# A change to a kernel

A Trainium2 kernel in raw Bass. Each change is traced through the code before it is run; then its result is given, and at the end why.

## The inputs

From the reference program:

~~~python
D_MODEL = 1024
BATCH = 1
SEQ = 512
DEPTH = 2
GLA_HEADS = 4
GLA_DK = 64
GLA_DV = 128
GLA_RANK = 16
GLA_TAU = 16.0
GLA_CHUNK = 64
DIFF_HEADS = 4
DIFF_DH = 64
DIFF_DV = 2 * DIFF_DH
Q_BLOCK = 128
A_QK = GLA_HEADS * GLA_DK
A_V = GLA_HEADS * GLA_DV
B_QK = DIFF_HEADS * 2 * DIFF_DH
B_V = DIFF_HEADS * DIFF_DV
EVEN_IN = 2 * A_QK + 2 * A_V + GLA_RANK + 2 * B_QK + B_V
EVEN_MIX = A_V + B_V
DIL_PATTERNS = ((128, 1), (512, 4), (2048, 16))
DIL_GROUPS = 3
DIL_HEADS = 4
DIL_DH = 128
ODD_IN = DIL_GROUPS * 3 * DIL_HEADS * DIL_DH
ODD_MIX = DIL_HEADS * DIL_DH
D_FF = 2816
CONV_W = 3
EPS = 1e-6
N_EVEN = (DEPTH + 1) // 2
N_ODD = DEPTH // 2
GRID_W = 64
CTX_LEN = 256
HEAD_DIM = 64
ATTN_WIDTH = D_MODEL // 2
N_Q_HEADS = ATTN_WIDTH // HEAD_DIM
N_KV_HEADS = 2
Q_GROUP = N_Q_HEADS // N_KV_HEADS
KV_WIDTH = N_KV_HEADS * HEAD_DIM
ATTN_SCALE = HEAD_DIM ** -0.5
ROPE_THETA = 10000.0
POOL_WINDOWS = (2, 4, 8, 16)
POOL_WIDTH = D_MODEL - ATTN_WIDTH
CHUNK = 128
N_MOD = 9
def setup_inputs(seed=0):
    out = dict(first_inputs(seed))
    for name, value in second_inputs(seed + 1).items():
        if name != "x":
            out[name + "_2"] = value
    return out
def setup_inputs(seed=0):
    import zlib
    import numpy as np
    out = dict(_drawn_inputs(seed))
    spreads = {}
    factors = {'norm_ffn': 2.999,
     'ev_b_a': 2.961,
     'ev_gla_gain': 6.311,
     'ev_dq_gain': 4.566,
     'ev_dk_gain': 4.969,
     'ev_lq1': 6.184,
     'ev_lk1': 8.0,
     'ev_diff_gain': 4.793,
     'od_q_gain': 8.0,
     'od_k_gain': 8.0,
     'ffn_conv_b': 6.192,
     'ctx_2': 8.0,
     'c_ctx_2': 4.253,
     'b_mod_2': 5.589,
     'norm_g_2': 3.245,
     'qk_norm_g_2': 8.0,
     'pool_scale_2': 8.0,
     'v_norm_g_2': 21.575,
     'b_sp_2': 31.081,
     'ev_lq2': 8.0,
     'ev_lk2': 8.0}
    for name, (base, spread) in spreads.items():
        noise = np.random.default_rng([zlib.crc32(name.encode()), seed]).standard_normal(out[name].shape)
        drawn = base * np.exp(spread * noise) if base else spread * noise
        out[name] = __import__('jax').numpy.asarray(drawn.astype(out[name].dtype))
    for name, factor in factors.items():
        out[name] = (out[name] * factor).astype(out[name].dtype)
    return out
~~~

## The kernel

This version passes the check below. Parts that the changes do not touch are left out, as marked.

~~~python
from contextlib import ExitStack
import numpy as np
import concourse.bass as bass
from concourse import mybir
F32 = mybir.dt.float32
F32R = mybir.dt.float32r
U32 = mybir.dt.uint32
ALU = mybir.AluOpType
ACT = mybir.ActivationFunctionType
AX_X = mybir.AxisListType.X
P = 128
D = 1024
DC = D // P
S = 512
TT = S // P
CTX = 256
FF = 2816
FC = FF // P
SLAB = 2048
WPOOL = 512
GROUPS = [(0, 8), (8, 16), (16, FC)]
EPS = 1e-6
N_MOD = 9
DIL = (1, 4, 16)
POOL_WINDOWS = (2, 4, 8, 16)
PLAN = {}
_n = 0
for _name, _k in [("even_in", 13), ("even_out", 4), ("conv0", 34), ("odd_in0", 9), ("odd_in1", 9), ("odd_out", 4),
                  ("conv1", 34), ("ctx_ffn", 34), ("ctx_kv", 1), ("ffn00", 34), ("a_in", 5),
                  ("a_out", 4), ("ffn01", 34), ("ffn10", 34), ("c_in", 8), ("c_out", 4), ("ffn11", 34)]:
    PLAN[_name] = (_n, _k)
    _n += _k
NSLAB = _n
ROUND = {}
for _name, _k in [("even", 1), ("conv0", 3), ("odd", 1), ("conv1", 3), ("ctx_ffn", 3), ("ffn00", 3), ("a", 1),
                  ("ffn01", 3), ("ffn10", 3), ("c", 1), ("ffn11", 3)]:
    for _j in range(_k):
        ROUND[_name, _j] = len(ROUND)
NORM = {n: i for i, n in enumerate(["mix0", "cffn0", "mix1", "cffn1", "ctx0", "m00", "ctx1", "m01", "m02", "m10",
                                    "m11", "m12"])}
NORM_ROUND = {"ctx0": None, "ctx1": ("ctx_ffn", 2), "mix0": None, "cffn0": ("even", 0), "mix1": ("conv0", 2),
              "cffn1": ("odd", 0), "m00": ("conv1", 2), "m01": ("ffn00", 2), "m02": ("a", 0), "m10": ("ffn01", 2),
              "m11": ("ffn10", 2), "m12": ("c", 0)}
RSTD_SLOT = {n: 1 if n == "m00" else 0 for n in NORM}
TOKENS = {n: CTX if n in ("ctx0", "ctx1") else S for n in NORM}
SPLIT = {}
_n = 0
for _name, _k in [("mix0", 8), ("even", 8), ("cffn0", 8), ("conv0", FC), ("mix1", 8), ("odd", 4), ("cffn1", 8),
                  ("conv1", FC), ("ctx0", 8), ("ctx_ffn", FC), ("ctx1", 8), ("m00", 8), ("ffn00", FC), ("m01", 8),
                  ("a", 8), ("m02", 8), ("ffn01", FC), ("m10", 8), ("ffn10", FC), ("m11", 8), ("c", 8), ("m12", 8),
                  ("ffn11", FC)]:
    SPLIT[_name] = (_n, _k)
    _n += _k
PC = {}
_n = 0
for _name, _k in [("eps", 1), ("norm_mix", 16), ("norm_ffn", 16), ("conv_w", 2 * 3 * 2 * FC), ("conv_b", 2 * 2 * FC),
                  ("norm_g", 48), ("b_mod", 144), ("b_a", 2), ("gla_gain", 1), ("dq_gain", 1), ("dk_gain", 1),
                  ("diff_gain", 1), ("lam4", 4), ("odq", 1), ("odk", 1), ("qkn", 2), ("pool_scale", 4),
                  ("v_norm", 8)]:
    PC[_name] = _n
    _n += _k
NPAR = _n
KC_IDENT, KC_M1024, KC_M128, KC_M64, KC_CAUSAL, KC_ONES = 0, 128, 256, 384, 512, 640
NKEEP = 768
KE_GLA, KE_SCAN, NEVEN = 0, 128, 640
KO_NEAR, KO_G1, KO_G2, NODD = 0, 2048, 2176, 2304
KA_ROT, KA_COS, KA_SIN, KA_CNT, NA = 0, 128, 640, 1152, 1152 + 2048
NEG = -1e30
SM_MAX, SM_SUM = 8, 12
LN_EXP_SET = 6
LAMBDA_INIT = 0.2
SILU_CH = {n: FC * i for i, n in enumerate(["conv0", "conv1", "ctx_ffn", "ffn00", "ffn01", "ffn10", "ffn11"])}
CONV_CH = {"conv0": 0, "conv1": FC}
MOD = {"conv0": (0, 0, 1, 0), "conv1": (0, FC, 1, 2 * FC), "ffn00": (0, 2 * FC, 2, 4 * FC),
       "ffn01": (0, 4 * FC, 2, 6 * FC), "ffn10": (16, 6 * FC, 2, 8 * FC)}
NBLOCK = 2 * N_MOD * DC
def build(nc, stream, mod_stream, c_rows, params, xT, ctxT, keep, k_even, k_odd, k_a, w_a2, pool_w, w_spT, b_sp, out):
    def ts(i, n):
        return bass.ts(i, n)
    with ExitStack() as es:
        def sb(name, shape, dt=F32):
            return es.enter_context(nc.sbuf_tensor(name, shape, dt))
        def sem(name):
            return es.enter_context(nc.semaphore(name))
        x = sb("x", [P, DC, S])
        h_hi = sb("h_hi", [P, DC, S], F32R)
        h_lo = sb("h_lo", [P, DC, S], F32R)
        raw = sb("raw", [P, 2, SLAB])
        whi = sb("whi", [P, 2, SLAB], F32R)
        wlo = sb("wlo", [P, 2, SLAB], F32R)
        stg = sb("stg", [P, 2, S])
        sq = sb("sq", [P, 2, S])
        rstd = sb("rstd", [P, 2, S])
        par = sb("par", [P, NPAR])
        kp = sb("kp", [P, NKEEP])
        modT = sb("modT", [P, 144, 2])
        modA = sb("modA", [P, 8, 8])
        gates = sb("gates", [P, 7, 8])
        kctx = sb("kctx", [P, CTX])
        vctx = sb("vctx", [P, 2, P])
        ident_r = sb("ident_r", [P, P], F32R)
        causal_r = sb("causal_r", [P, P], F32R)
        small = sb("small", [P, 64])
        crow = sb("crow", [P, 2, D])
        mraw = sb("mraw", [P, 2, D])
        ident = kp[:, KC_IDENT:KC_IDENT + P]
        causal = kp[:, KC_CAUSAL:KC_CAUSAL + P]
        ones = kp[:, KC_ONES:KC_ONES + P]
        mean_of = {D: kp[:, KC_M1024:KC_M1024 + P], 128: kp[:, KC_M128:KC_M128 + P], 64: kp[:, KC_M64:KC_M64 + P]}
        def scope(tensors):
            made = []
            with ExitStack() as own:
                for name, shape, *dt in tensors:
                    made.append(own.enter_context(nc.sbuf_tensor(name, shape, dt[0] if dt else F32)))
            return made
        mid_hi, mid_lo, sg, cg, cv = scope([
            ("mid_hi", [P, 2, 8, S], F32R), ("mid_lo", [P, 2, 8, S], F32R), ("sg", [P, 2, S]),
            ("cg", [P, 2, S]), ("cv", [P, 2, S])])
        _, cx = scope([("below_cx", [P, 34 * S]), ("cx", [P, DC, CTX])])
        res = {S: x, CTX: cx}
        (aq, ak, sag, bq, bk, av, bv, arT, wa2, ke, gt, decay, attm, gb, kk, kkT, gst) = scope([
            ("aq", [P, 2, S]), ("ak", [P, 2, S]), ("sag", [P, 4, S]), ("bq", [P, 4, S]), ("bk", [P, 4, S]),
            ("av", [P, TT, S]), ("bv", [P, TT, S]), ("arT", [16, S]), ("wa2", [16, 256]), ("ke", [P, NEVEN]),
            ("gt", [P, 4, S]), ("decay", [P, 2, 8]), ("attm", [P, 2, S]), ("gb", [P, 2, S]), ("kk", [P, 2, S]),
            ("kkT", [P, 2, S]), ("gst", [P, 2, 7, P])])
        _, *dtmp = scope([("below", [P, 24 * S + S + 256 + NEVEN + 4 * S + 16 + 2 * S]),
                          ("dP", [P, 2, 2 * S]), ("dW", [P, 2, S]), ("dWT", [P, 2, S])])
        oq, okk, ov, ko, ko_r, oP, oW, oWT, oo = scope([
            ("oq", [P, 6, S]), ("okk", [P, 6, S]), ("ov", [P, 3, TT, 256]), ("ko", [P, NODD]), ("ko_r", [P, NODD], F32R),
            ("oP", [P, 2, 768]), ("oW", [P, 2, 768]), ("oWT", [P, 2, 768]), ("oo", [P, 4, S])])
        qa, kall, vall, pp, pa, pb, pd, ka, wpool, rot, aP, aW, aWT = scope([
            ("qa", [P, 4, S]), ("kall", [P, CTX + S]), ("vall", [P, 6, P]), ("pp", [P, 4, 16 + S]),
            ("pa", [P, 16 + S]), ("pb", [P, 16 + S]), ("pd", [P, 4, S]), ("ka", [P, NA]), ("wpool", [P, 4, P]),
            ("rot", [P, 2, S]), ("aP", [P, 2, 768]), ("aW", [P, 2, 768]), ("aWT", [P, 2, 768])])
        u, vt, wsp, bsp, sv, vss = scope([
            ("u", [P, 8, S]), ("vt", [P, TT, D]), ("wsp", [P, 8, P]), ("bsp", [P, 8, P]), ("sv", [P, 2, S]),
            ("vss", [P, 16])])
        pairs = [es.enter_context(nc.psum_tensor(f"banks{i}", [P, 2, 512], F32)) for i in range(4)]
        flat = [p_[:].rearrange("p b n -> p (b n)") for p_ in pairs]
        bank = [pairs[i // 2][:, i % 2, :] for i in range(8)]
        acc = [[bank[0], bank[1]], [bank[2], bank[3]]]
        aux = bank[4:8]
        raw_loaded = [sem("raw_loaded0"), sem("raw_loaded1")]
        whi_done = sem("whi_done")
        wlo_done = sem("wlo_done")
        wlo_pool_done = sem("wlo_pool_done")
        slab_done = sem("slab_done")
        stg_ready = sem("stg_ready")
        hi_done = sem("hi_done")
        lo_done = sem("lo_done")
        x_written = sem("x_written")
        x_loaded = sem("x_loaded")
        par_loaded = sem("par_loaded")
        stage_loaded = sem("stage_loaded")
        sq_ready = sem("sq_ready")
        stat_done = sem("stat_done")
        rstd_ready = sem("rstd_ready")
        dve_step = sem("dve_step")
        act_step = sem("act_step")
        pool_step = sem("pool_step")
        tap_done = sem("tap_done")
        center_done = sem("center_done")
        silu_done = sem("silu_done")
        ctx_loaded = sem("ctx_loaded")
        mod_loaded = [sem("mod_loaded0"), sem("mod_loaded1")]
        mod_col = sem("mod_col")
        crow_loaded = sem("crow_loaded")
        crow_ready = sem("crow_ready")
        small_ready = sem("small_ready")
        masks_ready = sem("masks_ready")
        stored = sem("stored")
        def att_sems(n):
            return {k: sem(f"{n}_{k}") for k in ("scores", "negmax", "probs", "weights", "turned", "copied", "mixed",
                                                 "taken")}
        def hn_sems(n):
            return {k: sem(f"{n}_{k}") for k in ("sq", "stat", "rstd", "out")}
        sem_diff, sem_odd, sem_a = att_sems("diff"), att_sems("odd"), att_sems("rope")
        hn = hn_sems("hn")
        HN = {}
        n = 0
        for name, k in [("qk", 8), ("gla", 4), ("diff", 4), ("odd0", 12), ("odd1", 12), ("a", 5), ("ctx", 1)]:
            HN[name] = (n, k)
            n += k
        gla = {k: sem(f"gla_{k}") for k in ("la", "abs", "b", "eb", "kk", "turned", "copied", "kv", "state", "att",
                                            "masked", "out", "taken", "lastdiff")}
        lam_sem = {k: sem(f"lam_{k}") for k in ("prod", "sum", "exp")}
        rope = {k: sem(f"rope_{k}") for k in ("rot", "done")}
        poolm = {k: sem(f"poolm_{k}") for k in ("diff", "mixed")}
        cmix = {k: sem(f"cmix_{k}") for k in ("ss", "rs", "v", "mixed", "sv")}
        DIFF_U = [(hd, t) for hd in range(4) for t in range(TT)]
        ODD_U = [(hh, r) for hh in range(2) for r in range(4)]
        A_U = [(hd, t) for hd in range(8) for t in range(TT)]
        def slab_of(name, i=0):
            return PLAN[name][0] + i
        def needs_round(e, norm, c):
            r = NORM_ROUND[norm]
            if r is None:
                e.wait_ge(ctx_loaded if norm == "ctx0" else x_loaded, 16)
            else:
                e.wait_ge(x_written, 8 * ROUND[r] + c + 1)
        def projections_taken(e, name):
            end = PLAN[name][0] + PLAN[name][1]
            e.wait_ge(whi_done, end + 2)
            e.wait_ge(wlo_done, end + 2)
        block = es.enter_context(nc.Block())
        @block.sync
        def _(sp):
            sp.dma_start(x[:], xT.rearrange("(c p) t -> p c t", p=P)).then_inc(x_loaded, 16)
            for s in range(2):
                sp.dma_start(raw[:, s, :], stream[s]).then_inc(raw_loaded[s], 16)
            def load(s, slot, at):
                sp.wait_ge(wlo_done, s - 1)
                sp.wait_ge(wlo_pool_done, s - 1)
                sp.dma_start(raw[:, slot, :], at).then_inc(raw_loaded[slot], 16)
            def loads(a, b):
                with sp.Fori(0, (b - a) // 2) as i:
                    for j in range(2):
                        load(a + j + 2 * i, (a + j) % 2,
                             stream[bass.ds(a + j + 2 * i, 1), :, :].rearrange("a p n -> (a p) n"))
                if (b - a) % 2:
                    load(b - 1, (b - 1) % 2, stream[b - 1])
            first = slab_of("conv1", 30)
            loads(2, first)
            sp.wait_ge(stg_ready, SPLIT["conv1"][0] + FC)
            sp.dma_start(cx[:], ctxT.rearrange("(c p) t -> p c t", p=P)).then_inc(ctx_loaded, 16)
            loads(first, NSLAB)
            sp.wait_ge(x_written, 8 * (ROUND["ffn11", 2] + 1))
            sp.dma_start(out.rearrange("(c p) t -> p c t", p=P), x[:]).then_inc(stored, 16)
            sp.wait_ge(stored, 16)
        @block.tensor
        def _(pe):
            mm = nc.tensor.matmul
            def slab_split(s):
                pe.wait_ge(whi_done, s + 1)
                pe.wait_ge(wlo_done, s + 1)
                pe.wait_ge(wlo_pool_done, s + 1)
            def w_tile(w, slot, kc, j, n=P):
                return w[:, slot, kc * 256 + j * P:kc * 256 + j * P + n]
            def slab_out(s, slot, a_hi, a_lo, K, T, js=(0, 1), split0=None):
                slab_split(s)
                for kc in range(K):
                    if split0 is not None:
                        pe.wait_ge(hi_done, split0 + kc + 1)
                        pe.wait_ge(lo_done, split0 + kc + 1)
                    for j in js:
                        o = acc[slot][j][:, 0:T]
                        hi, lo = w_tile(whi, slot, kc, j), w_tile(wlo, slot, kc, j)
                        mm(o, hi, a_hi[:, kc, 0:T], start=(kc == 0), stop=False)
                        mm(o, hi, a_lo[:, kc, 0:T], start=False, stop=False)
                        last = mm(o, lo, a_hi[:, kc, 0:T], start=False, stop=(kc == K - 1))
                last.then_inc(slab_done, 1)
            def slab_tokens(s, slot, tiles, col0=0, ncol=256):
                slab_split(s)
                for i, tok in enumerate(tiles):
                    o = acc[slot][i // 2][:, 256 * (i % 2):256 * (i % 2) + ncol]
                    for kc in range(DC):
                        w_h = whi[:, slot, kc * 256 + col0:kc * 256 + col0 + ncol]
                        w_l = wlo[:, slot, kc * 256 + col0:kc * 256 + col0 + ncol]
                        a_h, a_l = h_hi[:, kc, tok], h_lo[:, kc, tok]
                        mm(o, a_h, w_h, start=(kc == 0), stop=False)
                        mm(o, a_l, w_h, start=False, stop=False)
                        last = mm(o, a_h, w_l, start=False, stop=(kc == DC - 1))
                last.then_inc(slab_done, 1)
            def slabs(s0, n, a_hi, a_lo, K, T, split0=None):
                peel = min(2, n) if split0 is not None else 0
                for i in range(peel):
                    slab_out(s0 + i, (s0 + i) % 2, a_hi, a_lo, K, T, split0=split0 if i == 0 else None)
                if (n - peel) // 2 > 1:
                    with pe.Fori(0, (n - peel) // 2) as i:
                        for j in range(2):
                            s = s0 + peel + j
                            slab_out(s + 2 * i, s % 2, a_hi, a_lo, K, T)
                    rest = s0 + peel + (n - peel) // 2 * 2
                else:
                    rest = s0 + peel
                for s in range(rest, s0 + n):
                    slab_out(s, s % 2, a_hi, a_lo, K, T)
            def stat(norm, c, T):
                n = 8 * NORM[norm] + c
                pe.wait_ge(sq_ready, n + 1)
                mm(aux[0][:, 0:T], mean_of[D], sq[:, n % 2, 0:T], start=(c == 0), stop=(c == 7)).then_inc(stat_done, 1)
            def slabs_and_stats(s0, a_hi, a_lo, K, T, norm, split0=None):
                for i in range(4):
                    slab_out(s0 + i, (s0 + i) % 2, a_hi, a_lo, K, T, split0=split0 if i == 0 else None)
                    if norm and i == 1 and NORM[norm]:
                        pe.wait_ge(rstd_ready, NORM[norm])
                    if norm and i >= 1:
                        stat(norm, 2 * i - 2, TOKENS[norm])
                        stat(norm, 2 * i - 1, TOKENS[norm])
                if norm:
                    stat(norm, 6, TOKENS[norm])
                    stat(norm, 7, TOKENS[norm])
            def ffn(name, split_h, T, norm, early=None):
                s, n0 = slab_of(name), SPLIT[name][0]
                slabs(s, 8, h_hi, h_lo, DC, T, split0=SPLIT[split_h][0])
                slabs(s + 8, 8, h_hi, h_lo, DC, T)
                slabs(s + 16, 4, mid_hi[:, 0], mid_lo[:, 0], 8, T, split0=n0)
                slabs(s + 20, 6, h_hi, h_lo, DC, T)
                slabs(s + 26, 4, mid_hi[:, 1], mid_lo[:, 1], 8, T, split0=n0 + 8)
                if early:
                    for c in range(8):
                        stat(early, c, TOKENS[early])
                slabs_and_stats(s + 30, mid_hi[:, 0], mid_lo[:, 0], 6, T, norm, split0=n0 + 16)
            def head_stats(name, tiles, width, T=S):
                for i in tiles:
                    n = HN[name][0] + i
                    pe.wait_ge(hn["sq"], n + 1)
                    mm(aux[n % 2][:, 0:T], mean_of[width], sq[:, n % 2, 0:T], start=True, stop=True)\
                        .then_inc(hn["stat"], 1)
            def attention(sems, n0, end, scores, nblocks, w_ap, mix):
                def score(n):
                    if n >= n0 + 2:
                        pe.wait_ge(sems["probs"], n - 1)
                    scores(n, acc[n % 2]).then_inc(sems["scores"], 1)
                def turn(n):
                    pe.wait_ge(sems["weights"], n + 1)
                    if n >= 1:
                        pe.wait_ge(sems["copied"], n)
                    for b in range(nblocks(n)):
                        last = nc.tensor.transpose(aux[b // 4][:, (b % 4) * P:(b % 4) * P + P],
                                                   w_ap[:, n % 2, b * P:(b + 1) * P], ident)
                    last.then_inc(sems["turned"], 1)
                def mixed(n):
                    pe.wait_ge(sems["copied"], n + 1)
                    mix(n).then_inc(sems["mixed"], 1)
# ... lines 326 to 334 left out
            def masked(dst, lhsT, rhs, col, mask):
                mm(dst, lhsT, rhs, start=True, stop=False)
                w = mask.shape[1]
                return mm(dst[:, col:col + w], ident_r[:], mask, start=False, stop=True)
# ... lines 339 to 341 left out
            s = slab_of("even_in")
            slab_out(s, s % 2, h_hi, h_lo, DC, S, js=(0,), split0=SPLIT["mix0"][0])
            slabs(s + 1, 5, h_hi, h_lo, DC, S)
            for i in range(6, 9):
                slab_out(s + i, (s + i) % 2, h_hi, h_lo, DC, S)
                head_stats("qk", [2 * i - 12, 2 * i - 11], 64)
            toks = [slice(t * P, (t + 1) * P) for t in range(TT)]
# ... lines 349 to 374 left out
            def gla_att(hd):
                p, b = hd // 2, 64 * (hd % 2)
                if hd >= 2:
                    pe.wait_ge(gla["masked"], hd - 1)
                for t in range(TT):
                    tk = slice(t * P, (t + 1) * P)
                    last = mm(aux[hd % 2][:, tk], ak[b:b + 64, p, tk], aq[b:b + 64, p, tk], start=True, stop=True)
                last.then_inc(gla["att"], 1)
# ... lines 383 to 406 left out
            def diff_scores(n, dst):
                hd, t = DIFF_U[n]
                for c in range(2):
                    last = masked(dst[c][:, 0:(t + 1) * P], bq[64 * c:64 * c + 64, hd, t * P:(t + 1) * P],
                                  bk[64 * c:64 * c + 64, hd, 0:(t + 1) * P], t * P, causal_r[:])
                return last
            def diff_mix(n):
                hd, t = DIFF_U[n]
                if t == 0 and hd >= 2:
                    pe.wait_ge(sem_diff["taken"], hd - 1)
                for b in range(t + 1):
                    last = mm(aux[2 + hd % 2][:, t * P:(t + 1) * P], bv[:, b, hd * P:(hd + 1) * P],
                              dtmp[2][:, n % 2, b * P:(b + 1) * P], start=(b == 0), stop=(b == t))
                return last
            pe.wait_ge(masks_ready, 2)
            attention(sem_diff, 0, 16, diff_scores, lambda n: DIFF_U[n][1] + 1, dtmp[1], diff_mix)
            head_stats("diff", range(4), 128)
            slabs_and_stats(slab_of("even_out"), h_hi, h_lo, DC, S, "cffn0", split0=SPLIT["even"][0])
            ffn("conv0", "cffn0", S, "mix1")
            for ps in range(2):
                s = slab_of(f"odd_in{ps}")
                for i in range(6):
                    slab_out(s + i, (s + i) % 2, h_hi, h_lo, DC, S, split0=SPLIT["mix1"][0] if ps + i == 0 else None)
                    if i:
                        head_stats(f"odd{ps}", [2 * i - 2, 2 * i - 1], 128)
# ... lines 432 to 438 left out
                def odd_scores(n, dst):
                    hh, r = ODD_U[n % 8]
                    masked(dst[0], oq[:, hh, r:S:4], okk[:, hh, :], 0, ko_r[:, KO_NEAR + r * S:KO_NEAR + (r + 1) * S])
                    for g, k in ((1, KO_G1), (2, KO_G2)):
                        last = masked(dst[1][:, (g - 1) * P:g * P], oq[:, 2 * g + hh, r:S:4],
                                      okk[:, 2 * g + hh, r:S:4], 0, ko_r[:, k:k + P])
                    return last
                def odd_mix(n):
                    hh, r = ODD_U[n % 8]
                    if r == 0 and n // 4 >= 2:
                        pe.wait_ge(sem_odd["taken"], n // 4 - 1)
                    o = aux[2 + hh % 2][:, r * P:(r + 1) * P]
                    for b in range(6):
                        v = ov[:, 0, b, hh * P:(hh + 1) * P] if b < 4 else ov[:, b - 3, r, hh * P:(hh + 1) * P]
                        last = mm(o, v, oWT[:, n % 2, b * P:(b + 1) * P], start=(b == 0), stop=(b == 5))
                    return last
# ... lines 455 to 457 left out
            ffn("conv1", "cffn1", S, "m00", early="ctx0")
            ffn("ctx_ffn", "ctx0", CTX, "ctx1")
            s = slab_of("ctx_kv")
            split0 = SPLIT["ctx1"][0]
            slab_split(s)
            slot = s % 2
            for kc in range(DC):
                pe.wait_ge(hi_done, split0 + kc + 1)
                pe.wait_ge(lo_done, split0 + kc + 1)
                o = acc[slot][0][:, 0:CTX]
                mm(o, w_tile(whi, slot, kc, 0), h_hi[:, kc, 0:CTX], start=(kc == 0), stop=False)
                mm(o, w_tile(whi, slot, kc, 0), h_lo[:, kc, 0:CTX], start=False, stop=False)
                mm(o, w_tile(wlo, slot, kc, 0), h_hi[:, kc, 0:CTX], start=False, stop=(kc == 7))
            for i in range(2):
                o = acc[slot][1][:, P * i:P * i + P]
                for kc in range(DC):
                    a_h, a_l = h_hi[:, kc, i * P:(i + 1) * P], h_lo[:, kc, i * P:(i + 1) * P]
                    mm(o, a_h, w_tile(whi, slot, kc, 1), start=(kc == 0), stop=False)
# ... lines 476 to 479 left out
            s = slab_of("a_in")
            slab_out(s, s % 2, h_hi, h_lo, DC, S, split0=SPLIT["m01"][0])
            slab_out(s + 1, (s + 1) % 2, h_hi, h_lo, DC, S)
            head_stats("a", [0, 1], 64)
            slot = (s + 2) % 2
            slab_split(s + 2)
            for kc in range(DC):
                o = acc[slot][0][:]
                mm(o, w_tile(whi, slot, kc, 0), h_hi[:, kc, :], start=(kc == 0), stop=False)
                mm(o, w_tile(whi, slot, kc, 0), h_lo[:, kc, :], start=False, stop=False)
                mm(o, w_tile(wlo, slot, kc, 0), h_hi[:, kc, :], start=False, stop=(kc == 7))
            for i in range(4):
                o = acc[slot][1][:, P * i:P * i + P]
                for kc in range(DC):
                    a_h, a_l = h_hi[:, kc, i * P:(i + 1) * P], h_lo[:, kc, i * P:(i + 1) * P]
                    mm(o, a_h, w_tile(whi, slot, kc, 1), start=(kc == 0), stop=False)
# ... lines 496 to 499 left out
            def rotate(i):
                pe.wait_ge(hn["out"], HN["a"][0] + i + 1)
                if i >= 2:
                    pe.wait_ge(rope["done"], i - 1)
                src = qa[:, i, :] if i < 4 else kall[:, CTX:]
                mm(aux[2 + i % 2][:], ka[:, KA_ROT:KA_ROT + P], src, start=True, stop=True).then_inc(rope["rot"], 1)
            head_stats("a", [2, 3], 64)
            rotate(0)
            rotate(1)
            slab_out(s + 3, (s + 3) % 2, h_hi, h_lo, DC, S)
            head_stats("a", [4], 64)
            rotate(2)
            rotate(3)
            slab_out(s + 4, (s + 4) % 2, h_hi, h_lo, DC, S)
            head_stats("ctx", [0], 64, CTX)
            rotate(4)
            projections_taken(pe, "a_in")
            pe.wait_ge(rope["done"], 5)
            pe.wait_ge(hn["out"], HN["ctx"][0] + 1)
            def a_scores(n, dst):
                hd, t = A_U[n]
                b = 64 * (hd // 4)
                q = qa[b:b + 64, hd % 4, t * P:(t + 1) * P]
                mm(dst[0][:], q, kall[b:b + 64, 0:512], start=True, stop=True)
                return mm(dst[1][:, 0:256], q, kall[b:b + 64, 512:768], start=True, stop=True)
            def a_mix(n):
                hd, t = A_U[n]
                b = 64 * (hd // 4)
                if t == 0 and hd >= 2:
                    pe.wait_ge(sem_a["taken"], hd - 1)
                for k in range(6):
                    last = mm(aux[2 + hd % 2][b:b + 64, t * P:(t + 1) * P], vall[:, k, b:b + 64],
                              aWT[:, n % 2, k * P:(k + 1) * P], start=(k == 0), stop=(k == 5))
                return last
# ... lines 534 to 538 left out
            pe.wait_ge(stg_ready, SPLIT["a"][0] + 8)
            slabs_and_stats(slab_of("a_out"), h_hi, h_lo, DC, S, "m02", split0=SPLIT["a"][0])
            ffn("ffn01", "m02", S, "m10")
            ffn("ffn10", "m10", S, "m11")
            s = slab_of("c_in")
            slab_out(s, s % 2, h_hi, h_lo, DC, S, split0=SPLIT["m11"][0])
            for i in range(1, 4):
                slab_out(s + i, (s + i) % 2, h_hi, h_lo, DC, S)
            for i in range(4):
                slab_tokens(s + 4 + i, (s + 4 + i) % 2, toks)
            pe.wait_ge(cmix["v"], TT)
            pe.wait_ge(stage_loaded, 112)
            for g in range(8):
# ... lines 552 to 556 left out
                last.then_inc(cmix["mixed"], 1)
            slabs_and_stats(slab_of("c_out"), h_hi, h_lo, DC, S, "m12", split0=SPLIT["c"][0])
            ffn("ffn11", "m12", S, None)
        @block.scalar
        def _(act):
            step = [0]
            def link(ins):
                step[0] += 1
                ins.then_inc(act_step, 1)
                act.wait_ge(act_step, step[0])
            A = nc.scalar.activation
            def split_next(s, i2=0):
                if s + 2 < NSLAB:
                    act.wait_ge(raw_loaded[s % 2], 16 * ((s + 2) // 2 + 1) + 8 * i2)
                    act.wait_ge(slab_done, s + 1 + i2)
                    A(whi[:, s % 2, :], raw[:, s % 2, :], ACT.Copy).then_inc(whi_done, 1)
            def square(norm, c, T):
                needs_round(act, norm, c)
                n = 8 * NORM[norm] + c
                if n >= 2:
                    act.wait_ge(stat_done, n - 1)
                A(sq[:, n % 2, 0:T], res[T][:, c, :], ACT.Square).then_inc(sq_ready, 1)
            def load_ln_exp():
                act.add_instruction(mybir.InstLoadActFuncSet(act_func_set_id=LN_EXP_SET,
                                                             name=nc.get_next_instruction_name(),
                                                             engine=mybir.EngineType.Activation))
            def inv_rms(src, tmp, dst):
                link(A(tmp, src, ACT.Ln, bias=par[:, PC["eps"]:PC["eps"] + 1]))
                return A(dst, tmp, ACT.Exp, scale=-0.5)
            def norm(name, T):
                inverse(name, T)
                normed_hi(name, T)
            def normed_hi(name, T):
                for c in range(8):
                    split_hi(SPLIT[name][0] + c, h_hi[:, c, 0:T], T)
            def inverse(name, T):
                k = NORM[name]
                load_ln_exp()
                act.wait_ge(stat_done, 8 * k + 8)
                if hn_count[0]:
                    act.wait_ge(hn["out"], hn_count[0])
                r = rstd[:, RSTD_SLOT[name], 0:T]
                inv_rms(aux[0][:, 0:T], r, r).then_inc(rstd_ready, 1)
            hn_count = [0]
            def split_hi(n, dst, T=S):
                act.wait_ge(stg_ready, n + 1)
                A(dst, stg[:, n % 2, 0:T], ACT.Copy).then_inc(hi_done, 1)
            def head_square(n, src, T=S):
                if n >= 2:
                    act.wait_ge(hn["stat"], n - 1)
                A(sq[:, n % 2, 0:T], src, ACT.Square).then_inc(hn["sq"], 1)
            def head_inverse(n, T=S):
                act.wait_ge(hn["stat"], n + 1)
                if n >= 2:
                    act.wait_ge(hn["out"], n - 1)
                r = rstd[:, n % 2, 0:T]
                inv_rms(aux[n % 2][:, 0:T], r, r).then_inc(hn["rstd"], 1)
            def head_step(name, i, s, srcs):
                n = HN[name][0] + i
                for k in range(n - 2, n):
                    if k >= HN[name][0]:
                        head_inverse(k)
                act.wait_ge(whi_done, s + 3)
                for j, src in enumerate(srcs):
                    if j:
                        act.wait_ge(wlo_done, s + 3)
                    head_square(n + j, src)
                hn_count[0] = n + len(srcs)
            def head_norm(name, srcs, ready):
                n0 = HN[name][0]
                cnt = len(srcs)
                for i in range(cnt + 1):
                    if i < cnt:
                        ready(i)
                        head_square(n0 + i, srcs[i])
                    if i:
                        head_inverse(n0 + i - 1)
                hn_count[0] = n0 + cnt
            def mod_load(m, used, i2, per):
                act.wait_ge(mod_col, used + 2 * i2)
                if isinstance(i2, int):
                    src = mod_stream[m]
                else:
                    src = mod_stream[bass.ds(m + per * i2, 1), :, :].rearrange("a p n -> (a p) n")
                act.dma_start(mraw[:, m % 2], src).then_inc(mod_loaded[m % 2], 16)
            def ffn(name, kind, T, layer, norm_name, early=None):
                s0, n0 = slab_of(name), SPLIT[name][0]
                def chunk(s, slot, c, i2, n, dst):
# ... lines 645 to 651 left out
                    if kind == "conv":
                        wc = PC["conv_w"] + layer * 3 * 2 * FC
                        bc = PC["conv_b"] + layer * 2 * FC
                        act.wait_ge(stg_ready, n - 1 + i2)
                        A(cg[:, b, 0:T], g, ACT.Identity, scale=par[:, bass.ds(wc + 2 * 2 * FC + c + i2, 1)],
                          bias=par[:, bass.ds(bc + c + i2, 1)]).then_inc(center_done, 1)
                        A(cv[:, b, 0:T], v, ACT.Identity, scale=par[:, bass.ds(wc + 2 * 2 * FC + FC + c + i2, 1)],
                          bias=par[:, bass.ds(bc + FC + c + i2, 1)]).then_inc(center_done, 1)
                    else:
                        act.wait_ge(stg_ready, n - 1 + i2)
                        A(sg[:, b, 0:T], g, ACT.Silu).then_inc(silu_done, 1)
                    split_next(s, i2)
                    if mods:
                        mod_load(m + 1, q, i2, per)
                    if kind == "conv":
                        act.wait_ge(tap_done, 4 * (CONV_CH[name] + c) + 2 + 4 * i2)
                        A(sg[:, b, 0:T], cg[:, b, 0:T], ACT.Silu).then_inc(silu_done, 1)
                    act.wait_ge(stg_ready, n + 1 + i2)
                    A(dst, stg[:, b, 0:T], ACT.Copy).then_inc(hi_done, 1)
                    if mods and per == 2 and m + 2 < NBLOCK:
                        mod_load(m + 2, q + 1, i2, per)
                def up(s, c0, cnt, slot_mid):
                    assert (n0 + c0) % 2 == 0
                    tail = 2 if name in MOD and MOD[name][1] + MOD[name][2] * (c0 + cnt - MOD[name][0]) == NBLOCK else 0
                    for j in range(2):
                        chunk(s + j, (s + j) % 2, c0 + j, 0, n0 + c0 + j, mid_hi[:, slot_mid, j, 0:T])
                    with act.Fori(0, (cnt - tail) // 2 - 1) as i:
                        for j in range(2):
                            chunk(s + 2 + j, (s + j) % 2, c0 + 2 + j, 2 * i, n0 + c0 + 2 + j,
                                  mid_hi[:, slot_mid, bass.ds(2 * i + 2 + j, 1), 0:T])
                    for j in range(cnt - tail, cnt):
                        chunk(s + j, (s + j) % 2, c0 + j, 0, n0 + c0 + j, mid_hi[:, slot_mid, j, 0:T])
                up(s0, 0, 8, 0)
                up(s0 + 8, 8, 8, 1)
# ... lines 686 to 695 left out
            def last_round(s0, norm_name, T):
                for i in range(4):
                    split_next(s0 + i)
                    if norm_name:
                        square(norm_name, 2 * i, TOKENS[norm_name])
                        square(norm_name, 2 * i + 1, TOKENS[norm_name])
            def attention(sems, n0, end, width, ncomp, scale, p_ap, wt_ap):
                def expo(n):
                    act.wait_ge(sems["negmax"], n + 1)
                    if n >= n0 + 2:
                        act.wait_ge(sems["weights"], n - 1)
                    b = n % 2
                    for c in range(ncomp):
                        w = width(n)
                        last = A(p_ap[:, b, c * S:c * S + w], flat[b][:, c * S:c * S + w], ACT.Exp, scale=scale,
                                 bias=small[:, SM_MAX + 2 * b + c:SM_MAX + 2 * b + c + 1],
                                 accum_out=small[:, SM_SUM + 4 * b + c:SM_SUM + 4 * b + c + 1])
                    last.then_inc(sems["probs"], 1)
                def copy(n):
                    act.wait_ge(sems["turned"], n + 1)
                    if n >= 2:
                        act.wait_ge(sems["mixed"], n - 1)
                    w = width(n)
                    A(wt_ap[:, n % 2, 0:w], flat[2][:, 0:w], ACT.Copy).then_inc(sems["copied"], 1)
# ... lines 720 to 724 left out
            def take(name, i, dst, w=S):
                s = slab_of(name, i)
                act.wait_ge(slab_done, s + 1)
                if dst is not None:
                    A(dst, acc[s % 2][0][0:dst.shape[0], 0:w], ACT.Copy)
                split_next(s)
# ... lines 731 to 826 left out
            inverse("m00", S)
            ffn("ctx_ffn", "swiglu", CTX, 0, "ctx1")
            norm("ctx1", CTX)
            take("ctx_kv", 0, kctx[:], w=CTX)
            normed_hi("m00", S)
            ffn("ffn00", "swiglu", S, 0, "m01")
# ... lines 833 to 836 left out
            for i in range(2):
                take("a_in", i, qa[:, 2 * i, :])
                head_step("a", 2 * i, slab_of("a_in", i), [qa[:, 2 * i, :], qa[:, 2 * i + 1, :]])
            take("a_in", 2, kall[:, CTX:])
            head_step("a", 4, slab_of("a_in", 2), [kall[:, CTX:]])
            take("a_in", 3, pp[:, 0, 8:8 + S])
            head_inverse(HN["a"][0] + 4)
            head_square(HN["ctx"][0], kctx[:], CTX)
            take("a_in", 4, pp[:, 2, 8:8 + S])
            head_inverse(HN["ctx"][0], CTX)
            hn_count[0] += 1
            projections_taken(act, "a_in")
# ... lines 849 to 890 left out
        def _(dve):
            V = nc.vector
            step = [0]
            def link(ins):
                step[0] += 1
                ins.then_inc(dve_step, 1)
                dve.wait_ge(dve_step, step[0])
            WD = SLAB - WPOOL
            def split_next(s, i2=0):
                if s + 2 < NSLAB:
                    dve.wait_ge(whi_done, s + 3 + i2)
                    dve.wait_ge(slab_done, s + 1 + i2)
                    V.tensor_tensor(wlo[:, s % 2, 0:WD], raw[:, s % 2, 0:WD], whi[:, s % 2, 0:WD].bitcast(F32),
                                    ALU.subtract).then_inc(wlo_done, 1)
            def stg_free(n):
                if n >= 2:
                    dve.wait_ge(hi_done, n - 1)
                    dve.wait_ge(lo_done, n - 1)
# ... lines 909 to 938 left out
            def mod_column(name, q, i2=0):
                cm, m0, per, q0 = MOD[name]
                m, w = (m0 + (q - q0) // 2, q % 2) if per == 1 else (m0 + q - q0, 0)
                dve.wait_ge(mod_loaded[m % 2], 16 * (m // 2 + 1) + 8 * per * i2)
                if q:
                    dve.wait_ge(mod_col, q + 2 * i2)
                V.scalar_tensor_tensor(out=flat[3], in0=mraw[:, m % 2], scalar=1.0, in1=crow[:, w], op0=ALU.mult,
                                       op1=ALU.mult, accum_out=modT[:, bass.ds(m + per * i2, 1), w])\
                    .then_inc(mod_col, 1)
            def mod_bias(name):
                cm, m0, per, q0 = MOD[name]
                n = per * (FC - cm)
                dve.wait_ge(mod_col, q0 + 2 * (FC - cm))
                b0 = PC["b_mod"] + m0
                for w in range(2 if per == 1 else 1):
                    link(V.tensor_tensor(modT[:, m0:m0 + n, w], modT[:, m0:m0 + n, w], par[:, b0:b0 + n], ALU.add))
            adapted = [0]
            def adapt(norms, halves):
                for n, ly, j, w in norms:
                    k = 72 * ly + 8 * (3 * j + 1)
                    g = par[:, PC["norm_g"] + 24 * ly + 8 * j:PC["norm_g"] + 24 * ly + 8 * j + 8]
                    V.scalar_tensor_tensor(out=modA[:, n, :], in0=modT[:, k:k + 8, w], scalar=1.0, in1=g, op0=ALU.add,
                                           op1=ALU.mult).then_inc(small_ready, 1)
                for n, ly, j, w in halves:
                    k = 72 * ly + 8 * (3 * j + 2)
                    V.tensor_scalar(gates[:, n, :], modT[:, k:k + 8, w], 1.0 if j == 1 else 0.5, None, ALU.mult)\
                        .then_inc(small_ready, 1)
                adapted[0] += len(norms) + len(halves)
                dve.wait_ge(small_ready, 1 + adapted[0])
            def ffn(name, kind, T, layer, gate, early=None):
                s0, n0 = slab_of(name), SPLIT[name][0]
                def chunk(s, slot, c, i2, n):
                    b = n % 2
                    g, v = acc[slot][0], acc[slot][1]
                    if kind == "conv":
                        wc = PC["conv_w"] + layer * 3 * 2 * FC
                        k0 = CONV_CH[name] + c
                        for h, (buf, ps) in enumerate(((cg, g), (cv, v))):
                            dve.wait_ge(center_done, 2 * k0 + h + 1 + 2 * i2)
                            for tap, sh in ((1, 1), (0, 2)):
# ... lines 979 to 985 left out
                        dve.wait_ge(tap_done, 4 * k0 + 4 + 4 * i2)
                        right = cv[:, b, 0:T]
                    else:
                        right = v[:, 0:T]
                    dve.wait_ge(silu_done, SILU_CH[name] + c + 1 + i2)
                    dve.wait_ge(hi_done, n - 1 + i2)
                    dve.wait_ge(lo_done, n - 1 + i2)
                    V.tensor_tensor(stg[:, b, 0:T], sg[:, b, 0:T], right, ALU.mult).then_inc(stg_ready, 1)
                    if kind != "conv":
                        split_next(s, i2)
# ... lines 996 to 999 left out
                def up(s, c0, cnt):
                    for j in range(2):
                        chunk(s + j, (s + j) % 2, c0 + j, 0, n0 + c0 + j)
                    with dve.Fori(0, cnt // 2 - 1) as i:
                        for j in range(2):
                            chunk(s + 2 + j, (s + j) % 2, c0 + 2 + j, 2 * i, n0 + c0 + 2 + j)
                def round_(s, r, a=0, b=4):
                    for i in range(a, b):
                        residual((s, i), r, T, gate)
# ... lines 1009 to 1019 left out
            def head_out(name, i, src, gain, dst, T=S):
                n = HN[name][0] + i
                dve.wait_ge(hn["rstd"], n + 1)
                V.scalar_tensor_tensor(out=dst, in0=src, scalar=gain, in1=rstd[:, n % 2, 0:T], op0=ALU.mult,
                                       op1=ALU.mult).then_inc(hn["out"], 1)
            def head_norm(name, srcs, gain):
                for i, src in enumerate(srcs):
                    head_out(name, i, src, gain, src)
# ... lines 1028 to 1070 left out
            def take(name, i, dst, w=S):
                s = slab_of(name, i)
                dve.wait_ge(slab_done, s + 1)
                if dst is not None:
                    V.tensor_copy(dst, acc[s % 2][1][:, 0:w])
                split_next(s)
# ... lines 1077 to 1095 left out
            def qk_out(i):
                t_ = (bq, bk)[i // 4][:, i % 4, :]
                g = PC["dq_gain"] if i < 4 else PC["dk_gain"]
                head_out("qk", i, t_, par[:, g:g + 1], t_)
# ... lines 1100 to 1177 left out
            def diff_after(n):
                hd, t = DIFF_U[n]
                if t == TT - 1:
                    dve.wait_ge(sem_diff["mixed"], n + 1)
                    V.tensor_copy(bq[:, hd, :], aux[2 + hd % 2][:]).then_inc(sem_diff["taken"], 1)
            attention(sem_diff, 0, 16, 2, 0.125, dtmp[0], dtmp[1], lambda n: DIFF_U[n][1] + 1, diff_after)
            dve.wait_ge(sem_diff["taken"], 4)
            def free(i):
                stg_free(n0 + 4 + i)
# ... lines 1187 to 1202 left out
                def odd_out(i):
                    qk, j, g = (oq, okk)[i % 2], 2 * (i // 2), (PC["odq"], PC["odk"])[i % 2]
                    for k in range(2):
                        head_out(f"odd{ps}", 2 * i + k, qk[:, j + k, :], par[:, g:g + 1], qk[:, j + k, :])
# ... lines 1207 to 1221 left out
                def odd_after(n):
                    hh, r = ODD_U[n % 8]
                    if r == 3:
                        dve.wait_ge(sem_odd["mixed"], n + 1)
                        V.tensor_copy(oo[:, n // 4, :].rearrange("p (n r) -> p r n", r=4),
                                      aux[2 + hh][:].rearrange("p (r n) -> p r n", r=4)).then_inc(sem_odd["taken"], 1)
# ... lines 1228 to 1236 left out
            def before_last_round():
                adapt([(0, 0, 0, 1), (1, 0, 1, 1), (2, 0, 0, 0), (3, 0, 1, 0)],
                      [(0, 0, 0, 1), (1, 0, 0, 0)])
                norm("ctx0", CTX, lambda c: modA[:, 0, c:c + 1], (0, 1))
            ffn("conv1", "conv", S, 1, None, early=before_last_round)
            ffn("ctx_ffn", "swiglu", CTX, 0, 0)
            norm("ctx1", CTX, lambda c: modA[:, 1, c:c + 1], (24, 1))
            norm("m00", S, lambda c: modA[:, 2, c:c + 1], (0, 0), chunks=range(2))
            take("ctx_kv", 0, vctx[:].rearrange("p t n -> p (t n)"), w=CTX)
            qn = PC["qkn"]
            norm("m00", S, lambda c: modA[:, 2, c:c + 1], (0, 0), chunks=range(2, 8))
# ... lines 1248 to 1254 left out
            def a_out(i):
                t_ = qa[:, i, :] if i < 4 else kall[:, CTX:]
                g = qn if i < 4 else qn + 1
                head_out("a", i, t_, par[:, g:g + 1], t_)
            def rotary(i):
                t_ = qa[:, i, :] if i < 4 else kall[:, CTX:]
                dve.wait_ge(rope["rot"], i + 1)
                if i:
                    dve.wait_ge(rope["done"], i)
                link(V.tensor_tensor(rot[:, 0, :], aux[2 + i % 2][:], ka[:, KA_SIN:KA_SIN + S], ALU.mult))
                link(V.tensor_tensor(rot[:, 1, :], t_, ka[:, KA_COS:KA_COS + S], ALU.mult))
                V.tensor_tensor(t_, rot[:, 0, :], rot[:, 1, :], ALU.add).then_inc(rope["done"], 1)
# ... lines 1267 to 1281 left out
            rotary(4)
            head_out("ctx", 0, kctx[:], par[:, qn + 1:qn + 2], kall[:, 0:CTX], CTX)
            projections_taken(dve, "a_in")
            def a_after(n):
                hd, t = A_U[n]
                if t == TT - 1:
                    b = 64 * (hd // 4)
                    dve.wait_ge(sem_a["mixed"], n + 1)
                    V.tensor_copy(qa[b:b + 64, hd % 4, :], aux[2 + hd % 2][b:b + 64, :]).then_inc(sem_a["taken"], 1)
# ... lines 1291 to 1336 left out
        def _(pool):
            G = nc.gpsimd
            WD = SLAB - WPOOL
            step = [0]
            def link(ins):
                step[0] += 1
                ins.then_inc(pool_step, 1)
                pool.wait_ge(pool_step, step[0])
            def split_w(slot, whi_at, done_at):
                pool.wait_ge(whi_done, whi_at)
                if done_at is not None:
                    pool.wait_ge(slab_done, done_at)
                G.tensor_tensor(wlo[:, slot, WD:], raw[:, slot, WD:], whi[:, slot, WD:].bitcast(F32), ALU.subtract)\
                    .then_inc(wlo_pool_done, 1)
            def splits(s0, n):
                loop = max(0, min(n, NSLAB - 2 - s0)) // 2
                if loop > 1:
                    with pool.Fori(0, loop) as i:
                        for j in range(2):
                            split_w((s0 + j) % 2, s0 + j + 3 + 2 * i, s0 + j + 1 + 2 * i)
                else:
                    loop = 0
                for s in range(s0 + 2 * loop, s0 + n):
                    if s + 2 < NSLAB:
                        split_w(s % 2, s + 3, s + 1)
            def split_h(name, T=S, first=0, count=8):
                for c in range(first, first + count):
                    n = SPLIT[name][0] + c
                    pool.wait_ge(hi_done, n + 1)
                    G.tensor_tensor(h_lo[:, c, 0:T], stg[:, n % 2, 0:T], h_hi[:, c, 0:T].bitcast(F32), ALU.subtract)\
                        .then_inc(lo_done, 1)
            def ffn(name, T, early=None):
                s0, n0 = slab_of(name), SPLIT[name][0]
                def up(s, c0, cnt, slot_mid):
                    with pool.Fori(0, cnt // 2) as i:
                        for j in range(2):
                            split_w((s + j) % 2, s + j + 3 + 2 * i, s + j + 1 + 2 * i)
                            pool.wait_ge(hi_done, n0 + c0 + j + 1 + 2 * i)
                            G.tensor_tensor(mid_lo[:, slot_mid, bass.ds(2 * i + j, 1), 0:T],
                                            stg[:, (n0 + c0 + j) % 2, 0:T].unsqueeze(1),
                                            mid_hi[:, slot_mid, bass.ds(2 * i + j, 1), 0:T].bitcast(F32),
                                            ALU.subtract).then_inc(lo_done, 1)
                up(s0, 0, 8, 0)
# ... lines 1380 to 1400 left out
            ffn("conv1", S, early="ctx0")
            ffn("ctx_ffn", CTX)
            split_h("ctx1", CTX)
            splits(slab_of("ctx_kv"), 1)
            split_h("m00", S)
# ... lines 1406 to 1410 left out
            W = 16 + S
# ... lines 1412 to 1434 left out
def columns(a):
    a = np.asarray(a, np.float32).reshape(-1)
    if a.size < P:
        a = np.concatenate([a, np.zeros(P - a.size, np.float32)])
    return a.reshape(-1, P).T
def slab(w, cols):
    part = np.concatenate([w[:, a:b] for a, b in cols], axis=1)
    out = np.zeros((8 * P, 256), np.float32)
    out[:part.shape[0], :part.shape[1]] = part
    return out.reshape(8, P, 256).transpose(1, 0, 2).reshape(P, SLAB)
def ffn_slabs(up, down):
    def ups(a, b):
        return [slab(up, [(c * P, c * P + P), (FF + c * P, FF + c * P + P)]) for c in range(a, b)]
    def downs(a, b):
        return [slab(down[a * P:b * P], [(256 * i, 256 * i + 256)]) for i in range(4)]
    (a0, b0), (a1, b1), (a2, b2) = GROUPS
    return ups(a0, b0) + ups(a1, b1) + downs(a0, b0) + ups(a2, b2) + downs(a1, b1) + downs(a2, b2)
def wide(w, at, n):
    return [slab(w, [(at + 256 * i, at + 256 * i + 256)]) for i in range(n)]
# ... lines 1454 to 1483 left out
def modulation_stream(w_mod):
    w = np.asarray(w_mod).reshape(2, D, N_MOD * DC, P).transpose(0, 2, 3, 1)
    return np.ascontiguousarray(w).reshape(NBLOCK, P, D)
def parameter_table(i):
    g = {k: np.asarray(v) for k, v in i.items()}
    def both(a):
        return np.concatenate([a.reshape(-1), a.reshape(-1)])
# ... lines 1491 to 1542 left out
def kernel(**inputs):
# ... lines 1544 to 1562 left out
    aps = {n: nc.dram_tensor(n, a.shape, mybir.dt.from_np(a.dtype), kind="ExternalInput").ap()
           for n, a in arrays.items()}
    out = nc.dram_tensor("out", (D, S), F32, kind="ExternalOutput").ap()
# ... lines 1566 to 1569 left out
~~~

## The check

Each version is built for the chip and then run in the instruction-level simulator with its race detector on. The run must end, and the outputs must be finite and agree with the reference within bounds. A version can fail by a data race, a semaphore race, a deadlock, NaN or inf, wrong values, a read of memory that it has not written, or a refusal by the build. The simulator fills memory that was never written with NaN and refuses most reads of bytes that still belong to an earlier tile. The race detector takes semaphore waits and drains, with what follows from them, as order. Queue order serves between TensorE's matmuls and transposes, except in the row-tile case below; on another engine it does not order a compute instruction's write after an earlier compute instruction's read, whatever the distance. It also counts as data races, when nothing orders them, two engines on one PSUM bank and 32-partition quadrant, reads included; two matmuls from different row tiles of one tiling mode into one bank and quadrant; and two Pool instructions in which different Q7 cores both read or both write the same 16 partitions, the cores being counted from each operand's start partition. A wait on an engine's compute instruction covers its earlier compute instructions. Most reads of SBUF or PSUM bytes last written under another tensor's name are refused, padding included.

## Change 1, to the kernel above

~~~diff
--- before.py
+++ after.py
@@ -113,10 +113,11 @@
                 for name, shape, *dt in tensors:
                     made.append(own.enter_context(nc.sbuf_tensor(name, shape, dt[0] if dt else F32)))
             return made
-        mid_hi, mid_lo, sg, cg, cv = scope([
+        _, mid_hi, mid_lo, sg, cg, cv = scope([
+            ("below_mid", [P, 456]),
             ("mid_hi", [P, 2, 8, S], F32R), ("mid_lo", [P, 2, 8, S], F32R), ("sg", [P, 2, S]),
             ("cg", [P, 2, S]), ("cv", [P, 2, S])])
-        _, cx = scope([("below_cx", [P, 34 * S]), ("cx", [P, DC, CTX])])
+        _, cx = scope([("below_cx", [P, 34 * S + 456]), ("cx", [P, DC, CTX])])
         res = {S: x, CTX: cx}
         (aq, ak, sag, bq, bk, av, bv, arT, wa2, ke, gt, decay, attm, gb, kk, kkT, gst) = scope([
             ("aq", [P, 2, S]), ("ak", [P, 2, S]), ("sag", [P, 4, S]), ("bq", [P, 4, S]), ("bk", [P, 4, S]),
~~~

### Trace

1. The diff, hunk by hunk.
- First scope: a pad `below_mid` [P, 456] fp32 goes in front, so `mid_hi`, `mid_lo`, `sg`, `cg`, `cv` move up 1824 bytes per partition.
- Second scope: `below_cx` grows from 34·S to 34·S + 456, so `cx` moves up the same 1824 bytes.
- No instruction, semaphore, PSUM bank or loop index changes. The pads are never read or written.

2. Offsets in fp32 words from the common scope base, taking each scope as packed in order.
- Before: `mid_hi` 0–8192, `mid_lo` 8192–16384, `sg` 16384–17408, `cg` 17408–18432, `cv` 18432–19456, `cx` 17408–19456.
- After: `mid_hi` 456–8648, `mid_lo` 8648–16840, `sg` 16840–17864, `cg` 17864–18888, `cv` 18888–19912, `cx` 17864–19912.
- `cx` still lies exactly on `cg` + `cv` and starts where `sg` ends. The load's guard, `sp.wait_ge(stg_ready, SPLIT["conv1"][0] + FC)`, follows the last conv1 chunk's `stg` write, which waits `tap_done` and `silu_done`. It therefore covers the same bytes as before.

3. Alignment. 1824 = 57 × 32, so 4-byte element alignment holds (the Trainium skill, SBUF: an operand must start at a multiple of its element size). 32-byte alignment is also kept.

4. Space: does the kernel still fit? Permanent tensors, in words:
- `x`, `h_hi`, `h_lo`, `raw`, `whi`, `wlo`: 6 × 4096 = 24576
- `stg`, `sq`, `rstd`: 3072
- `par`: NPAR = 1+16+16+264+88+48+144+2+1+1+1+1+4+1+1+2+4+8 = 603
- `kp` 768, `modT` 288, `modA` 64, `gates` 56
- `kctx`, `vctx` 512; `ident_r`, `causal_r` 256; `small` 64
- `crow`, `mraw` 4096
- Sum: 34355 words = 137420 bytes.

5. Scope sizes, in words.
- Even: 24·512 = 12288, plus `arT` 512, `wa2` 256, `ke` 640, `gt` 2048, `decay` 16, four tensors of 1024, `gst` 1792, for 21648.
- dtmp: 16784 + 4096 = 20880.
- Odd: 3072×3 + 2304×2 + 1536×3 + 2048 = 20480.
- A: 2048+768+768+2112+528+528+2048+3200+512+1024+4608 = 18144.
- FFN and cx scopes after the change: 19912.
- The peak is still the untouched even scope, 21648 words = 86592 bytes.

6. The passing peak is 137420 + 86592 = 224012 bytes. That is above the ≈208 KiB (212992) the Trainium skill, SBUF, gives after the descriptor scratch, and below the 224 KiB active size (229376). Since the passing code builds at 224012, the limit in force is at least that. The changed scopes reach 137420 + 79648 = 217068 bytes, 6944 under a total that already builds, so space closes.

7. New overlaps. The added top range is 19456–19912, now the tail of `cv[:, 1]` and `cx[:, 7]`, plus the end of `cx[:, 6]` (chunk 6 spans 19400–19656). Who else owns it?
- Even scope: `gb` 16784–17808, `kk` to 18832, `kkT` to 19856, `gst` from 19856. `dW` is 18832–19856 and `dWT` 19856–20880.
- Odd scope: `oo` 18432–20480.
- New pairings in this range are `cv`/`cx` over `gst`, over `dWT` and over more of `kkT`, `dW` and `oo`.

8. Is `cv` written in conv0 while `gst` or `dWT` is still in use?
- `dWT` is read by `diff_mix` matmuls and `gst` belongs to the earlier GLA phase.
- The `A(cv[:, b, 0:T], v, ...)` write reads `acc`, so it has to follow this slab's `slab_done`. That wait sits in left-out lines 645–651.
- That slab's matmuls wait `hi_done`/`lo_done` of `cffn0`. Those come after the `even_out` residuals, which come after the attention.
- TensorE matmuls complete in program order (the Trainium skill, TensorE), so `slab_done` covers the `dWT` reads.
- GLA's VectorE work is covered through `stg_ready` → `hi_done`, since a wait covers that engine's earlier instructions.

9. Odd phase against `cv`.
- `oo` is first written in `odd_after`, on VectorE after `sem_odd["mixed"]`, long after conv0's last `cv` read.
- Head 2 of `oo` (19456–19968) is newly overlapped. Its readers feed the `odd` split and `odd_out`, and conv1's first up slab depends on that through `cffn1`.
- The full norm barrier orders it.

10. Shifted lower tensors.
- `mid_hi`, `mid_lo` and `sg` now reach 17864 instead of 17408. In the A scope (`aWT` 16608–18144) and C scope (under 10800) every FFN write follows an up slab gated by a norm of that mixer's output.
- Is anything staged early into a gap? `ko` 9216–11520, `ka` 8800–12000 and `wsp`/`bsp` 8192–10240 all fall inside `mid_lo` (8648–16840) or `mid_hi`, both before and after.
- `wsp` now starts in the tail of `mid_hi[:, 1]`. Slot 1 is last read by slabs `s + 26`–29, earlier than `mid_lo[:, 0]`'s reads in `s + 30`–33, so any wait covering the old overlap covers the new one. The staging lines are left out.
- `kctx` and `vctx` are permanent tensors. `cx` is dead after `ctx1`, before A-scope writes.

11. Names. Each moved tensor is still written under its own name before it is read: `cx` by the DMA, `sg`/`cg`/`cv` by the activations, `mid_*` by the splits.

12. Forecast. No fault follows from the printed lines. The riskiest new access is the `cx` DMA landing at 17864–19912 beside the live `sg` and over `cv`. The matching +456 in `below_cx` and `sp.wait_ge(stg_ready, SPLIT["conv1"][0] + FC)` close it. The version should pass.

Verdict before the run: it passes the check (chance of passing: 90 in 100).

### Result

The version passed the check. It also gave the right result on a Trainium2 chip.

## Why change 1 passed

A near version read memory that it had not written, or went out of bounds:

~~~text
RuntimeError: Attempt to read data for sbuf tensor cx (id: 34) accessed memory that's potentially conflicting with
  - sg (line 114, 
~~~

From that version to this one:

~~~diff
--- before.py
+++ after.py
@@ -118,5 +118,5 @@
             ("mid_hi", [P, 2, 8, S], F32R), ("mid_lo", [P, 2, 8, S], F32R), ("sg", [P, 2, S]),
             ("cg", [P, 2, S]), ("cv", [P, 2, S])])
-        _, cx = scope([("below_cx", [P, 34 * S]), ("cx", [P, DC, CTX])])
+        _, cx = scope([("below_cx", [P, 34 * S + 456]), ("cx", [P, DC, CTX])])
         res = {S: x, CTX: cx}
         (aq, ak, sag, bq, bk, av, bv, arT, wa2, ke, gt, decay, attm, gb, kk, kkT, gst) = scope([
~~~

The change is sound because both scopes move by the same 456 words, so `cx` keeps its place on top of `cg` and `cv` and stays clear of `sg`. With `below_mid` in front, `sg` spans words 16840–17864 from the scope base. `("below_cx", [P, 34 * S + 456])` starts `cx` at 17408 + 456 = 17864, exactly where `sg` ends.

This boundary is the fragile place. `cg` and `cv` are dead once conv1's chunks finish, and `sp.wait_ge(stg_ready, SPLIT["conv1"][0] + FC)` holds the `cx` load until then. `sg` is not dead. `ffn("ctx_ffn", "swiglu", CTX, 0, "ctx1")` writes `A(sg[:, b, 0:T], g, ACT.Silu)` while `cx` is the live residual (`res = {S: x, CTX: cx}`).

The near version kept `34 * S`, so `cx` began at 17408. Slot 1 of `sg` starts at 17352, and its 256 context columns run to 17608, over the first 200 words of `cx[:, 0, :]`. The next read of that chunk, likely in `residual` (left out), finds bytes last written as `sg`. That matches the message, "cx ... potentially conflicting with - sg". The rule is the check's: most reads of bytes last written under another tensor's name are refused. On a chip the overwrite would likely corrupt the context residual (not run). The passing version also gave the right result on the chip.

The trace in hindsight. Step 2 decided it. It showed that `cx` starts at 17864, where `sg` ends, and step 12 named the +456 in `below_cx` as the closing line.

Step 10 is false in "C scope (under 10800)": `u` 4096, `vt` 4096, `wsp`, `bsp` and `sv` 1024 each and `vss` 16 make 11280 words. The scope still ends inside `mid_lo` (8648–16840), so the argument is unchanged.

Steps 8, 9 and 10 rested on left-out lines: the chunk's `slab_done` wait, the readers of `oo`, and the staging of `ko`, `ka` and `wsp`. Step 2 assumed the scopes are packed in order from one base. The pass settles these doubts and the space limit in step 6.

To carry over. When a pad shifts one scope of hand-aliased SBUF tensors, recompute the word ranges of every tensor placed by a fixed offset over it, and confirm each still lands only on buffers that are dead during its lifetime (here `cx` on `cg`/`cv`, never on `sg`).
